# A change to a kernel

A Trainium2 kernel in Tile. Each change is traced through the code before it is run; then its result is given, and at the end why.

## The inputs

From the reference program:

~~~python
D_MODEL = 1024
BATCH = 1
SEQ = 256
DEPTH = 2
N_MIXERS = 2
N_ATTN_LAYERS = (DEPTH + 1) // 2
N_SSM_LAYERS = DEPTH // 2
D_FF = 2816
ATTN_HEADS = 16
ATTN_HEAD_DIM = 64
KV_RANK = 256
IDX_HEADS = 8
IDX_HEAD_DIM = 64
TOPK_MAX = 256
Q_BLOCK = 128
ATTN_Q_DIM = ATTN_HEADS * ATTN_HEAD_DIM
ATTN_IN = ATTN_Q_DIM + KV_RANK + IDX_HEADS * IDX_HEAD_DIM + IDX_HEAD_DIM + IDX_HEADS
SSM_INNER = 2 * D_MODEL
SSM_HEAD_DIM = 64
SSM_HEADS = SSM_INNER // SSM_HEAD_DIM
SSM_GROUPS = 4
SSM_STATE = 128
SSM_CONV = 4
SSM_CHUNK = 128
SSM_CONV_DIM = SSM_INNER + 2 * SSM_GROUPS * SSM_STATE
SSM_IN = SSM_INNER + SSM_CONV_DIM + SSM_HEADS
DEEPNORM_ALPHA = (2.0 * DEPTH) ** 0.25
DEEPNORM_BETA = (8.0 * DEPTH) ** -0.25
LN_EPS = 1e-5
RMS_EPS = 1e-6
kernel_name = 'hybrid_dsa_ssd_macaron_deepnorm'
~~~

The reference program's inputs, by name, type and shape:

~~~text
x: float32 [1, 256, 1024]
ln_g: float32 [2, 3, 1024]
ln_b: float32 [2, 3, 1024]
ffn1_w_in: float32 [2, 1024, 5632]
ffn1_w_out: float32 [2, 2816, 1024]
ffn2_w_in: float32 [2, 1024, 5632]
ffn2_w_out: float32 [2, 2816, 1024]
attn_w_in: float32 [1, 1024, 1864]
attn_kv_norm: float32 [1, 256]
attn_w_uk: float32 [1, 16, 64, 256]
attn_w_uv: float32 [1, 16, 256, 64]
attn_w_out: float32 [1, 1024, 1024]
ssm_w_in: float32 [1, 1024, 5152]
ssm_conv_w: float32 [1, 4, 3072]
ssm_conv_b: float32 [1, 3072]
ssm_dt_bias: float32 [1, 32]
ssm_a_log: float32 [1, 32]
ssm_d: float32 [1, 32]
ssm_norm_g: float32 [1, 2048]
ssm_w_out: float32 [1, 2048, 1024]
~~~

## The kernel

This version passes the check below. Parts that the changes do not touch are left out, as marked.

~~~python
from contextlib import ExitStack
import numpy as np
import concourse.bass as bass
import concourse.tile as tile
from concourse import mybir
from concourse._compat import with_exitstack
from concourse.masks import make_identity
F32 = mybir.dt.float32
F32R = mybir.dt.float32r
AF = mybir.ActivationFunctionType
ALU = mybir.AluOpType
AX = mybir.AxisListType
D = 1024
SEQ = 256
DEPTH = 2
DK = D // 128
FF = 2816
NJ = FF // 128
HEADS = 16
HD = 64
KVR = 256
IH = 8
TOPK = 64
INNER = 2048
SH = 32
SG = 4
ALPHA = (2.0 * DEPTH) ** 0.25
LN_EPS = 1e-5
RMS_EPS = 1e-6
MASKED = -1e30
TAKEN = -3e38
OQ, OC, OQI, OKI, OWI = 0, 1024, 1280, 1792, 1856
OZ, OXS, OB, OCC, ODT = 0, 2048, 4096, 4608, 5120
NA_ATTN = KVR + IH + HD
def chunk_units(cols, per):
    return [(k, min(per, DK - k), cols) for k in range(0, DK, per)]
def ffn_units(ws, wi, wo, wide, lag):
    def colblk(c0):
        return wi[:, c0:c0 + 128]
    def ktile(blk):
        n = blk.shape[1]
        return blk.reshape(DK, 128, n).transpose(1, 0, 2)
    def out_unit(j):
        ws.append(wo[j * 128:(j + 1) * 128])
# ... lines 45 to 55 left out
    for j in range(NJ - lag, NJ):
        out_unit(j)
def a_units(ws, blk, per):
    t = blk.reshape(DK, 128, -1).transpose(1, 0, 2)
    for k in range(0, DK, per):
        n = min(per, DK - k)
        ws.append(t[:, k:k + n].reshape(128, -1))
def b_units(ws, wi, c0, n):
    for c in range(c0, c0 + n * 128, 128):
        ws.append(wi[:, c:c + 128].reshape(DK, 128, 128).transpose(1, 0, 2).reshape(128, -1))
def attn_units(ws, wi, uk, uv, wo):
    blk = np.concatenate([wi[:, OC:OC + KVR], wi[:, OWI:OWI + IH], wi[:, OKI:OKI + HD]], axis=1)
    a_units(ws, blk, 3)
    a_units(ws, wi[:, OQ:OQ + 512], 2)
    b_units(ws, wi, OQI, 4)
    b_units(ws, wi, OQ + 512, 4)
    ukt = uk.transpose(2, 0, 1).reshape(KVR, HEADS * HD)
    uvt = uv.transpose(1, 0, 2).reshape(KVR, HEADS * HD)
    for w in (ukt, uvt):
        for r in range(2):
            ws.append(w[r * 128:(r + 1) * 128])
    for k in range(8):
        ws.append(wo[k * 128:(k + 1) * 128])
def ssd_units(ws, wi, wo):
    def zcol(g):
        return wi[:, OZ + g * 512:OZ + (g + 1) * 512]
    def out(g):
        for k in range(4 * g, 4 * g + 4):
            ws.append(wo[k * 128:(k + 1) * 128])
    blk = np.concatenate([wi[:, ODT:ODT + SH], zcol(0)], axis=1)
    a_units(ws, blk[:, :272], 3)
    a_units(ws, blk[:, 272:], 3)
    a_units(ws, zcol(1), 2)
    b_units(ws, wi, OB, 8)
    b_units(ws, wi, OXS, 4)
    for g in range(2):
        a_units(ws, zcol(g + 2), 2)
        b_units(ws, wi, OXS + (g + 1) * 512, 4)
    out(0)
    b_units(ws, wi, OXS + 3 * 512, 4)
    for g in range(1, SG):
        out(g)
WIDE = 2
LAG = 6
def all_units(v):
    ws = []
    ffn_units(ws, v['ffn1_w_in'][0], v['ffn1_w_out'][0], WIDE, LAG)
    attn_units(ws, v['attn_w_in'][0], v['attn_w_uk'][0], v['attn_w_uv'][0], v['attn_w_out'][0])
    ffn_units(ws, v['ffn2_w_in'][0], v['ffn2_w_out'][0], WIDE, LAG)
    ffn_units(ws, v['ffn1_w_in'][1], v['ffn1_w_out'][1], WIDE, LAG)
    ssd_units(ws, v['ssm_w_in'][0], v['ssm_w_out'][0])
    ffn_units(ws, v['ffn2_w_in'][1], v['ffn2_w_out'][1], WIDE, LAG)
    return ws
class Weights:
    def __init__(self, nc, raw_tile, split_pool, src, widths, slots, raws):
        self.nc, self.raw_tile, self.sp, self.src = nc, raw_tile, split_pool, src
        self.widths, self.slots, self.raws = widths, slots, raws
        self.offs = np.concatenate([[0], np.cumsum(np.array(widths) * 128)]).tolist()
        self.n = len(widths)
        self.loaded = self.made = self.done = 0
        self.raw, self.hl = {}, {}
    def load(self):
        u = self.loaded
        w = self.widths[u]
        t = self.raw_tile("raw")
        self.nc.sync.dma_start(t[:, :w], bass.AP(tensor=self.src.tensor, offset=self.offs[u],
                                                 ap=[[w, 128], [1, w]]))
        self.raw[u] = t
        self.loaded += 1
    def make(self, pool=False):
        nc, u = self.nc, self.made
        while self.loaded <= u:
            self.load()
        w = self.widths[u]
        raw = self.raw.pop(u)
        h = self.sp.tile([128, 1024], F32R, name=f"wh{u}", tag="wh", bufs=self.slots)
        lo = self.sp.tile([128, 1024], F32R, name=f"wl{u}", tag="wl", bufs=self.slots)
        nc.scalar.copy(h[:, :w], raw[:, :w])
        (nc.gpsimd if pool else nc.vector).tensor_sub(lo[:, :w], raw[:, :w], h[:, :w].bitcast(F32))
        self.hl[u] = (h, lo)
        self.made += 1
        self.prefetch()
    def prefetch(self):
        while self.loaded < self.n and self.loaded < self.made + self.raws:
            self.load()
    def pump(self, n=1, pool=False):
        while n and self.made < self.n and self.made < self.done + self.slots:
            self.make(pool)
            n -= 1
    def get(self, u):
        while self.made <= u:
            assert self.made < self.done + self.slots, (u, self.done)
            self.make()
        return self.hl[u]
    def retire(self, upto):
        while self.done < upto:
            self.hl.pop(self.done, None)
            self.done += 1
def head_banks(n, per):
    return [[b + p + 2 * i for i in range(per)] for b in range(0, n, 2 * per) for p in range(2)]
def bcast_rows(ap, off, n):
    return bass.AP(tensor=ap.tensor, offset=ap.offset + off, ap=[[0, 128], [1, n]])
@with_exitstack
def trunk_kernel(ctx: ExitStack, tc: tile.TileContext, widths, x, ln_g, ln_b, wts, kvg, convp,
                 dt_bias, a_log, d_skip, norm_g, out):
    nc = tc.nc
    SLOTS, RAWS = 10, 4
    consts = ctx.enter_context(tc.tile_pool(name="consts", bufs=1))
    ring = ctx.enter_context(tc.tile_pool(name="ring", bufs=1))
    wk = ctx.enter_context(tc.tile_pool(name="wk", bufs=1))
    dram = ctx.enter_context(tc.tile_pool(name="dram", bufs=1, space=bass.MemoryType.DRAM))
    psum = ctx.enter_context(tc.tile_pool(name="psum", bufs=1, space=bass.MemoryType.PSUM))
    ctx.enter_context(tc.manual_schedule())
    cnt = [0]
    def nm(s):
        cnt[0] += 1
        return f"{s}_{cnt[0]}"
    def f4(s):
        return wk.tile([128, 1024], F32, name=nm(s), tag="f4", bufs=12)
    def f2(s):
        return wk.tile([128, 512], F32, name=nm(s), tag="f2", bufs=9)
    def f1(s):
        return wk.tile([128, 256], F32, name=nm(s), tag="f1", bufs=6)
    def r2(s):
        return wk.tile([128, 512], F32R, name=nm(s), tag="r2", bufs=10)
    def tiny(s, n=32):
        return wk.tile([128, n], F32, name=nm(s), tag=f"tiny{n}", bufs=14 if n == 32 else 4)
    def consts_w(s):
        return wk.tile([128, 64], F32, name=nm(s), tag="sp" + s, bufs=1)
    def pmm():
        return psum.tile([128, 512], F32, name=nm("pmm"), tag="pmm", bufs=2)
    def ptr():
        return psum.tile([128, 512], F32, name=nm("ptr"), tag="ptr", bufs=2)
    W = Weights(nc, f4, ring, wts, widths, SLOTS, RAWS)
    xs_ = []
    for t in range(2):
        xt = consts.tile([128, D], F32, name=f"x{t}")
        nc.sync.dma_start(xt, x[0, t * 128:(t + 1) * 128, :])
        xs_.append(xt)
    for _ in range(RAWS):
        W.load()
    ident = consts.tile([128, 128], F32, name="ident")
    make_identity(nc, ident)
    tri = consts.tile([128, 128], F32, name="tri")
    nc.gpsimd.memset(tri, 1.0)
    nc.gpsimd.affine_select(tri, tri, pattern=[[1, 128]], compare_op=ALU.is_ge, fill=0.0,
                            base=0, channel_multiplier=-1)
    after = consts.tile([128, 128], F32, name="after")
    nc.gpsimd.memset(after, 1.0)
    nc.gpsimd.affine_select(after, after, pattern=[[-1, 128]], compare_op=ALU.is_gt, fill=0.0,
                            base=0, channel_multiplier=1)
    cbias = consts.tile([128, 128], F32, name="cbias")
    nc.gpsimd.memset(cbias, 0.0)
    nc.gpsimd.affine_select(cbias, cbias, pattern=[[-1, 128]], compare_op=ALU.is_ge, fill=MASKED,
                            base=0, channel_multiplier=1)
    mhalf = consts.tile([128, 1], F32, name="mhalf")
    nc.gpsimd.memset(mhalf, -0.5)
    kvg_sb = consts.tile([128, 2], F32, name="kvg_sb")
    nc.gpsimd.dma_start(kvg_sb, kvg)
    convp_sb = consts.tile([128, 5, 24], F32, name="convp_sb")
    nc.gpsimd.dma_start(convp_sb, convp)
    dtb = consts.tile([128, SH], F32, name="dtb")
    nc.gpsimd.dma_start(dtb, bcast_rows(dt_bias, 0, SH))
    al = consts.tile([128, SH], F32, name="al")
    nc.gpsimd.dma_start(al, bcast_rows(a_log, 0, SH))
    dsk = consts.tile([128, SH], F32, name="dsk")
    nc.gpsimd.dma_start(dsk, bcast_rows(d_skip, 0, SH))
    def rsqrt_pool(src, eps):
        n = src.shape[1]
        e = tiny("rse")
        nc.gpsimd.tensor_scalar(e[:, :n], src, float(eps), None, op0=ALU.add)
        o = tiny("rs")
        nc.gpsimd.tensor_tensor(o[:, :n], e[:, :n], mhalf.to_broadcast([128, n]) if n > 1 else mhalf, op=ALU.pow)
        return o[:, :n]
    def split_psum(H, L, ps):
        nc.scalar.copy(H, ps)
        nc.vector.tensor_sub(L, ps, H.bitcast(F32))
    def mm3(ps, lh, ll, rh, rl, first, last):
        nc.tensor.matmul(ps, lh, rh, start=first, stop=False)
        nc.tensor.matmul(ps, lh, rl, start=False, stop=False)
        nc.tensor.matmul(ps, ll, rh, start=False, stop=last)
    class XT:
        def __init__(self):
            self.H = wk.tile([128, DK, SEQ], F32R, name=nm("xTH"), tag="xTH", bufs=1)
            self.L = wk.tile([128, DK, SEQ], F32R, name=nm("xTL"), tag="xTL", bufs=1)
        def fill(self, t):
            for hf in range(2):
                ps = ptr()
                for i in range(4):
                    k = 4 * hf + i
                    nc.tensor.transpose(ps[:, i * 128:(i + 1) * 128], xs_[t][:, k * 128:(k + 1) * 128], ident)
                sl = (slice(None), slice(4 * hf, 4 * hf + 4), slice(t * 128, (t + 1) * 128))
                split_psum(self.H[sl], self.L[sl], ps.rearrange("p (k t) -> p k t", k=4))
    def load_ln(i):
        g, b = f4("lng"), f4("lnb")
        nc.gpsimd.dma_start(g, bcast_rows(ln_g, i * D, D))
        nc.gpsimd.dma_start(b, bcast_rows(ln_b, i * D, D))
        return g, b
    def layernorm(t, acc, c, gb):
        g, b = gb
        st = tiny("st", 16)
        for hf in range(2):
            sl = slice(hf * 512, (hf + 1) * 512)
            nc.vector.scalar_tensor_tensor(xs_[t][:, sl], acc[hf], c / ALPHA, xs_[t][:, sl],
                                           op0=ALU.mult, op1=ALU.add)
            nc.vector.bn_stats(st[:, hf * 6:hf * 6 + 6], xs_[t][:, sl])
        mv = tiny("mv", 16)
        nc.vector.bn_aggr(mv[:, :2], st[:, :12].rearrange("p (a b) -> p a b", a=2))
        rstd = rsqrt_pool(mv[:, 1:2], LN_EPS / ALPHA ** 2)
        for hf in range(2):
            sl = slice(hf * 512, (hf + 1) * 512)
            nc.vector.scalar_tensor_tensor(xs_[t][:, sl], xs_[t][:, sl], mv[:, 0:1], g[:, sl],
                                           op0=ALU.subtract, op1=ALU.mult)
            nc.vector.scalar_tensor_tensor(xs_[t][:, sl], xs_[t][:, sl], rstd, b[:, sl],
                                           op0=ALU.mult, op1=ALU.add)
    def accs(only=None):
        return {t: [psum.tile([128, 512], F32, name=nm("acc"), tag=f"acc{t}{h}", bufs=1) for h in range(2)]
                for t in range(2) if only in (None, t)}
    def proj_a(ps, xT, t, u0, n, per, retire, k0=0, k1=DK):
        for k in range(k0, k1):
            H, L = W.get(u0 + k // per)
            c = (k % per) * n
            sl = slice(t * 128, (t + 1) * 128)
            mm3(ps, xT.H[:, k, sl], xT.L[:, k, sl], H[:, c:c + n], L[:, c:c + n], k == 0, k == DK - 1)
            if retire and (k % per == per - 1 or k == DK - 1):
                W.retire(u0 + k // per + 1)
    def proj_b(ps, xT, u):
        H, L = W.get(u)
        for k in range(DK):
            c = slice(k * 128, (k + 1) * 128)
            mm3(ps, H[:, c], L[:, c], xT.H[:, k, :], xT.L[:, k, :], k == 0, k == DK - 1)
        W.retire(u + 1)
    def out_k(acc, t, lh, ll, u, first, last):
        H, L = W.get(u)
        for hf in range(2):
            c = slice(hf * 512, (hf + 1) * 512)
            mm3(acc[t][hf], lh, ll, H[:, c], L[:, c], first, last)
    def tail(acc, c, gb, ks, u, lhs, first, last):
        n = len(ks)
        nxt = None
        for t in range(2):
            for hf in range(2):
                for i, k in enumerate(ks):
                    H, L = W.get(u + i)
                    cs = slice(hf * 512, (hf + 1) * 512)
                    mm3(acc[t][hf], *lhs(k, t), H[:, cs], L[:, cs], first and i == 0, i == n - 1)
                    if t and hf:
                        W.retire(u + i + 1)
                        if i < n - 2:
                            W.pump(1, i % 2 == 1)
            if t and not last:
                nxt = XT()
                nxt.fill(0)
            layernorm(t, acc[t], c, gb)
            if not t:
                W.pump(8)
        return nxt
    def ffn(xT, u0, ln_i, last=False):
        W.raws = 7
        u = u0
        hH, hL = {}, {}
        for w in range(WIDE):
            hH[w], hL[w] = r2("hH"), r2("hL")
        def wide_post(t, w, ps):
            sil = f1("sil")
            nc.scalar.activation(sil, ps[:, :256], AF.Silu)
            h = f1("h")
            nc.vector.tensor_mul(h, ps[:, 256:], sil)
            return h
        def wide_tr(t, w, h):
            pt = ptr()
            for i in range(2):
                nc.tensor.transpose(pt[:, i * 128:(i + 1) * 128], h[:, i * 128:(i + 1) * 128], ident)
            v = pt[:, :256].rearrange("p (j t) -> p j t", j=2)
            sl = (slice(None), slice(None), slice(t * 128, (t + 1) * 128))
            split_psum(hH[w].rearrange("p (j t) -> p j t", j=2)[sl],
                       hL[w].rearrange("p (j t) -> p j t", j=2)[sl], v)
        pend = None
        for t in range(2):
            for w in range(WIDE):
                ps = pmm()
                proj_a(ps, xT, t, u + 4 * w, 512, 2, t == 1, 0, 5)
                if t == 0 and w == WIDE - 1:
                    xT.fill(1)
                proj_a(ps, xT, t, u + 4 * w, 512, 2, t == 1, 5)
                h = wide_post(t, w, ps)
                if pend:
                    wide_tr(*pend)
                pend = (t, w, h)
                if t:
                    W.pump(4)
        u += 4 * WIDE
        acc = accs()
        def lhs(j, t):
            s = slice((j % 2) * 256 + t * 128, (j % 2) * 256 + (t + 1) * 128)
            return hH[j // 2][:, s], hL[j // 2][:, s]
        for j in range(2 * WIDE, NJ):
            ps = pmm()
            proj_b(ps[:, :256], xT, u)
            if pend:
                wide_tr(*pend)
                pend = None
            W.pump(2)
            proj_b(ps[:, 256:], xT, u + 1)
            u += 2
            sil = f1("sil")
            nc.scalar.activation(sil, ps[:, :256], AF.Silu)
            h = f1("h")
            nc.vector.tensor_mul(h, ps[:, 256:], sil)
            if j % 2 == 0:
                hH[j // 2], hL[j // 2] = r2("hH"), r2("hL")
            s = slice((j % 2) * 256, (j % 2 + 1) * 256)
            nc.scalar.copy(hH[j // 2][:, s], h)
            nc.vector.tensor_sub(hL[j // 2][:, s], h, hH[j // 2][:, s].bitcast(F32))
            W.pump(2)
            if j >= LAG:
                jj = j - LAG
# ... lines 373 to 377 left out
        gb = load_ln(ln_i)
        return u + LAG, tail(acc, 0.5, gb, list(range(NJ - LAG, NJ)), u, lhs, False, last)
    def attention(xT, u, ln_i):
        qT = [f4("qT") for _ in range(2)]
        kiT = f1("kiT")
        cT = [r2("cT") for _ in range(2)]
        wsc = [tiny("wsc") for _ in range(2)]
        qv = [q.rearrange("p (k t) -> p k t", k=4) for q in qT]
# ... lines 386 to 400 left out
        def q_wide(t):
            ps = pmm()
            proj_a(ps, xT, t, uq, 512, 2, t == 1)
            qs[t] = f2("qs")
            nc.scalar.copy(qs[t], ps)
# ... lines 406 to 420 left out
        def q_tr(t):
            pt = ptr()
            for i in range(4):
                nc.tensor.transpose(pt[:, i * 128:(i + 1) * 128], qs[t][:, i * 128:(i + 1) * 128], ident)
            nc.scalar.copy(qv[0][:, :, t * 128:(t + 1) * 128], pt.rearrange("p (k t) -> p k t", k=4))
        def b_tile(dst, uu):
            ps = pmm()
            proj_b(ps[:, :256], xT, uu)
            nc.scalar.copy(dst, ps[:, :256])
            W.pump(1)
# ... lines 431 to 435 left out
        W.raws = 4
# ... lines 437 to 451 left out
        def scores(t):
            nk = 128 * (t + 1)
            sc = f1("sc")
            per = 512 // nk
            for hs in head_banks(IH, per):
                ps = ptr()
                for i, h in enumerate(hs):
                    p0 = (h % 2) * 64
                    nc.tensor.matmul(ps[:, i * nk:(i + 1) * nk],
                                     qiT[p0:p0 + 64, (h // 2) * 256 + t * 128:(h // 2) * 256 + (t + 1) * 128],
                                     kiT[p0:p0 + 64, :nk], start=True, stop=True)
                r = f2("ridx")
                nc.scalar.activation(r, ps, AF.Relu, scale=HD ** -0.5)
                for i, h in enumerate(hs):
                    if h == 0:
                        if t:
                            nc.vector.tensor_scalar(sc[:, :128], r[:, :128], wsc[t][:, 0:1], None, op0=ALU.mult)
                        nc.vector.scalar_tensor_tensor(sc[:, nk - 128:nk], r[:, nk - 128:nk], wsc[t][:, 0:1], cbias,
                                                       op0=ALU.mult, op1=ALU.add)
                    else:
                        nc.vector.scalar_tensor_tensor(sc[:, :nk], r[:, i * nk:(i + 1) * nk], wsc[t][:, h:h + 1],
                                                       sc[:, :nk], op0=ALU.mult, op1=ALU.add)
            score.append(sc)
        def topk(t, r0, r1):
            nk = 128 * (t + 1)
            sc = score[t]
            for r in range(r0, r1):
                m8 = tiny("m8")
                nc.vector.max(out=m8[:, :8], in_=sc[:, :nk])
                nc.vector.match_replace(out=sc[:, :nk], in_to_replace=m8[:, :8], in_values=sc[:, :nk],
                                        imm_value=TAKEN)
            if r1 == TOPK // 8:
                m = f1("mb")
                nc.vector.tensor_scalar(m[:, :nk], sc[:, :nk], -2e38, -MASKED, op0=ALU.is_gt, op1=ALU.mult)
                nc.vector.tensor_sub(m[:, nk - 128:nk], m[:, nk - 128:nk], cbias)
                mb.append(m)
        scores(0)
        scores(1)
        for i in range(4):
            topk(i // 2, 4 * (i % 2), 4 * (i % 2) + 4)
            b_tile(qv[1][:, i, :], u + i)
        u += 4
        kT = [f4("kT") for _ in range(2)]
        wk0, wk1 = W.get(u), W.get(u + 1)
        for m2 in range(4):
            ps = pmm()
            for i in range(2):
                m = 2 * m2 + i
                for r, (H, L) in enumerate((wk0, wk1)):
                    c = slice(m * 128, (m + 1) * 128)
                    rs = slice(r * 256, (r + 1) * 256)
                    mm3(ps[:, i * 256:(i + 1) * 256], H[:, c], L[:, c], cT[0][:, rs], cT[1][:, rs], r == 0, r == 1)
            nc.scalar.copy(kT[m2 // 2][:, (m2 % 2) * 512:(m2 % 2 + 1) * 512], ps)
        u += 2
        W.retire(u)
        v = [f4("v") for _ in range(2)]
        wv0, wv1 = W.get(u), W.get(u + 1)
        for t in range(2):
            for hf in range(2):
                ps = pmm()
                c = slice(hf * 512, (hf + 1) * 512)
                for r, (H, L) in enumerate((wv0, wv1)):
                    s = slice(r * 256 + t * 128, r * 256 + (t + 1) * 128)
                    mm3(ps, cT[0][:, s], cT[1][:, s], H[:, c], L[:, c], r == 0, r == 1)
                nc.scalar.copy(v[t][:, c], ps)
        u += 2
        W.retire(u)
        acc = accs(0)
        sums = [tiny("sums") for _ in range(2)]
        rsum = [tiny("rsum") for _ in range(2)]
        o = [f4("o") for _ in range(2)]
        oT, po = {}, {}
        def logits(t, hs):
            nk, per = 128 * (t + 1), len(hs)
            ps = pmm()
            for i, h in enumerate(hs):
                p0 = (h % 2) * 64
                hp = h // 2
                nc.tensor.matmul(ps[:, i * nk:(i + 1) * nk],
                                 qv[hp // 4][p0:p0 + 64, hp % 4, t * 128:(t + 1) * 128],
                                 kT[hp // 4][p0:p0 + 64, (hp % 4) * 256:(hp % 4) * 256 + nk],
                                 start=True, stop=True)
            lg = f2("lg")
            lv = lg.rearrange("p (h k) -> p h k", h=per)
            nc.vector.scalar_tensor_tensor(lv, ps.rearrange("p (h k) -> p h k", h=per), -(HD ** -0.5),
                                           mb[t][:, None, :nk].to_broadcast([128, per, nk]),
                                           op0=ALU.mult, op1=ALU.add)
            mx = tiny("mx")
            nc.vector.tensor_reduce(mx[:, :per], lv, axis=AX.X, op=ALU.min)
            return lg, lv, mx
        def exps(t, hs, lg, lv, mx):
            for i, h in enumerate(hs):
                nc.scalar.activation(lv[:, i, :], lv[:, i, :], AF.Exp, bias=mx[:, i:i + 1], scale=-1.0,
                                     accum_out=sums[t][:, h:h + 1])
        def p_tr(lg, lv, mx):
            pt = ptr()
            for i in range(4):
                nc.tensor.transpose(pt[:, i * 128:(i + 1) * 128], lg[:, i * 128:(i + 1) * 128], ident)
            pT = f2("pT")
            nc.scalar.copy(pT, pt)
            return pT
        def pv(t, hs, pT):
            hf = hs[0] // 8
            if hs[0] % 8 == 0:
                po[hf] = psum.tile([128, 512], F32, name=nm("po"), tag=f"acc1{hf}", bufs=1)
            for i, h in enumerate(hs):
                for kt in range(t + 1):
                    nc.tensor.matmul(po[hf][:, (h % 8) * 64:(h % 8 + 1) * 64],
                                     pT[:, (i * (t + 1) + kt) * 128:(i * (t + 1) + kt + 1) * 128],
                                     v[kt][:, h * 64:(h + 1) * 64], start=kt == 0, stop=kt == t)
            if hs[-1] % 8 == 7:
                s8 = slice(hf * 8, hf * 8 + 8)
                nc.vector.reciprocal(rsum[t][:, s8], sums[t][:, s8])
                nc.vector.tensor_mul(o[t][:, hf * 512:(hf + 1) * 512].rearrange("p (h d) -> p h d", h=8),
                                     po[hf].rearrange("p (h d) -> p h d", h=8),
                                     rsum[t][:, s8][:, :, None].to_broadcast([128, 8, 64]))
        def o_tr(t, hf):
            pt = ptr()
            for i in range(4):
                k = hf * 4 + i
                nc.tensor.transpose(pt[:, i * 128:(i + 1) * 128], o[t][:, k * 128:(k + 1) * 128], ident)
            oT[t, hf] = (r2("oH"), r2("oL"))
            split_psum(*oT[t, hf], pt)
        def lhs(k, t):
            s = slice((k % 4) * 128, (k % 4 + 1) * 128)
            H, L = oT[t, k // 4]
            return H[:, s], L[:, s]
        banks = [(t, hs) for t in range(2) for hs in head_banks(HEADS, 512 // (128 * (t + 1)))]
        lgs = {}
        lead = 2
        for i in range(len(banks) + lead):
            j = i - lead
            if j >= 0:
                pT = p_tr(*lgs.pop(j))
            if i < len(banks):
                lgs[i] = logits(*banks[i])
            if j >= 0:
                pv(*banks[j], pT)
            if i < len(banks):
                exps(*banks[i], *lgs[i])
            if i >= 4:
                W.pump(1)
            if j == 4:
                o_tr(0, 0)
            if j == 5:
                o_tr(0, 1)
        return u + 8, attn_tail(acc, load_ln(ln_i), u, lhs, o_tr)
    def attn_tail(acc, gb, u, lhs, o_tr):
        for hf in range(2):
            for k in range(8):
                H, L = W.get(u + k)
                cs = slice(hf * 512, (hf + 1) * 512)
                mm3(acc[0][hf], *lhs(k, 0), H[:, cs], L[:, cs], k == 0, k == 7)
            if hf == 0:
                o_tr(1, 0)
            else:
                o_tr(1, 1)
        layernorm(0, acc[0], 1.0, gb)
        W.pump(8)
        acc1 = accs(1)[1]
        for hf in range(2):
            for k in range(8):
                H, L = W.get(u + k)
                cs = slice(hf * 512, (hf + 1) * 512)
                mm3(acc1[hf], *lhs(k, 1), H[:, cs], L[:, cs], k == 0, k == 7)
                if hf:
                    W.retire(u + k + 1)
                    if k < 6:
                        W.pump(1, k % 2 == 1)
        nxt = XT()
        nxt.fill(0)
        layernorm(1, acc1, 1.0, gb)
        return nxt
    def ssd(xT, u, ln_i):
        zs = {}
        dtr = consts_w("dtr")
        dt, abc, acs = consts_w("dt"), tiny("abc"), {}
        adt = consts_w("adt")
        scr = dram.tile([2, SH, 128], F32, name="scr")
        def softplus():
            p = nc.gpsimd
            ab, r, rr, s = (consts_w(n) for n in ("ab", "r", "rr", "s"))
            e = ab
            p.tensor_scalar(ab, dtr, 0.0, None, op0=ALU.min)
            p.tensor_scalar(dt, dtr, 0.0, None, op0=ALU.max)
            p.tensor_sub(ab, ab, dt)
            nc.scalar.activation(e, ab, AF.Exp)
# ... lines 639 to 648 left out
            p.tensor_add(dt, dt, s)
            p.tensor_scalar(adt, dt, -1.0, None, op0=ALU.mult)
            for t in range(2):
                v = adt[:, t * 32:(t + 1) * 32]
                p.tensor_mul(v, v, abc)
        dend, eacs = tiny("dend"), tiny("eacs")
        def cumsums():
            pt = ptr()
            for t in range(2):
                v = adt[:, t * 32:(t + 1) * 32]
                nc.tensor.matmul(pt[:, t * 32:(t + 1) * 32], tri, v, start=True, stop=True)
                nc.tensor.matmul(pt[:32, 128 + t * 128:256 + t * 128], v, tri, start=True, stop=True)
            nc.tensor.matmul(pt[:, 64:96], after, adt[:, :32], start=True, stop=True)
            at = f1("at")
            nc.vector.tensor_copy(at[:32], pt[:32, 128:384])
            nc.gpsimd.dma_start(scr.rearrange("t h l -> h t l"), at[:32].rearrange("p (t l) -> p t l", t=2))
            for t in range(2):
                acs[t] = tiny("acs")
                nc.vector.tensor_copy(acs[t], pt[:, t * 32:(t + 1) * 32])
            nc.scalar.activation(dend, pt[:, 64:96], AF.Exp)
            nc.scalar.activation(eacs, pt[:, 32:64], AF.Exp)
        W.raws = 4
        for g in range(2):
            zs[g] = f4("zs")
        def z0(t):
            for c in range(2):
                ps = pmm()
                proj_a(ps[:, :272], xT, t, u + 3 * c, 272, 3, t == 1)
                if c == 0:
                    nc.vector.tensor_add(dtr[:, t * 32:(t + 1) * 32], ps[:, :32], dtb)
                    nc.scalar.activation(zs[0][:, t * 512:t * 512 + 240], ps[:, 32:272], AF.Silu)
                else:
                    nc.scalar.activation(zs[0][:, t * 512 + 240:t * 512 + 512], ps[:, :272], AF.Silu)
        def z_tok(g, t, uu, hook=None):
            ps = pmm()
            for k0 in (0, 4):
                if k0 and hook:
                    hook()
                proj_a(ps, xT, t, uu, 512, 2, t == 1, k0, k0 + 4)
                if k0:
                    nc.scalar.activation(zs[g][:, t * 512:(t + 1) * 512], ps, AF.Silu)
                yield
        z0(0)
        for _ in z_tok(1, 0, u + 6, lambda: xT.fill(1)):
            pass
        z0(1)
        softplus()
        W.pump(3)
        for _ in z_tok(1, 1, u + 6):
            pass
        u += 10
        bT, cTt = f4("bT"), f4("cTt")
        late = []
        def flush():
            while late:
                nc.scalar.activation(*late.pop(0), AF.Silu)
        def conv(ps, i, out_t):
            w = convp_sb
            a = f1("cv")
            nc.scalar.activation(a, ps[:, :256], AF.Identity, bias=w[:, 4, i:i + 1], scale=w[:, 3, i:i + 1])
            flush()
            for s in range(1, 4):
                nc.vector.scalar_tensor_tensor(a[:, s:], ps[:, :256 - s], w[:, 3 - s, i:i + 1], a[:, s:],
                                               op0=ALU.mult, op1=ALU.add)
            late.append((out_t, a))
        for i in range(8):
            ps = pmm()
            proj_b(ps[:, :256], xT, u + i)
            dst = bT if i < 4 else cTt
            conv(ps, 16 + i, dst[:, (i % 4) * 256:(i % 4 + 1) * 256])
            W.pump(2)
            if i == 5:
                cumsums()
        u += 8
        cbm = f4("cbm")
        btok = f2("btok")
        def b_tr():
            pt = ptr()
            for g in range(SG):
                nc.tensor.transpose(pt[:, g * 128:(g + 1) * 128], bT[:, g * 256:g * 256 + 128], ident)
            nc.scalar.copy(btok, pt)
        def cb(t):
            pt = ptr()
            for g in range(SG):
                c = slice(g * 256 + t * 128, g * 256 + (t + 1) * 128)
                nc.tensor.matmul(pt[:, g * 128:(g + 1) * 128], bT[:, c], cTt[:, c], start=True, stop=True)
            nc.vector.tensor_mul(cbm[:, t * 512:(t + 1) * 512].rearrange("p (g l) -> p g l", g=SG),
                                 pt.rearrange("p (g l) -> p g l", g=SG),
                                 tri[:, None, :].to_broadcast([128, SG, 128]))
        acc = accs()
        def hv(ap):
            return ap.rearrange("p (h d) -> p h d", h=8)
        def hb(ap, g):
            return ap[:, g * 8:(g + 1) * 8][:, :, None].to_broadcast([128, 8, 64])
        M, xsT, ngr = {}, {}, {}
        def decay_load(t, g):
            M[t, g] = f4("M")
            nc.gpsimd.dma_start(M[t, g], scr[t:t + 1, g * 8:(g + 1) * 8, :].rearrange("o h l -> o (h l)")
                                .to_broadcast([128, 1024]))
        def decay_seg(t, g):
            m = M[t, g]
            for h in range(8):
                hs = slice(h * 128, (h + 1) * 128)
                nc.vector.tensor_scalar(m[:, hs], m[:, hs], acs[t][:, g * 8 + h:g * 8 + h + 1], 0.0,
                                        op0=ALU.subtract, op1=ALU.min)
        def decay_exp(t, g):
            nc.scalar.activation(M[t, g], M[t, g], AF.Exp)
        def decay_cb(t, g):
            mv = M[t, g].rearrange("p (h l) -> p h l", h=8)
            nc.vector.tensor_mul(mv, mv, cbm[:, None, t * 512 + g * 128:t * 512 + (g + 1) * 128]
                                 .to_broadcast([128, 8, 128]))
        yT = {}
        def load_ng(g):
            ngr[g] = f2("ngr")
            nc.gpsimd.dma_start(ngr[g], bcast_rows(norm_g, g * 512, 512))
        def chain(g):
            y, xd, ss, st = {}, {}, {}, None
            def a(t):
                pt = ptr()
                for i in range(4):
                    nc.tensor.transpose(pt[:, i * 128:(i + 1) * 128], xsT[g][i][:, t * 128:(t + 1) * 128], ident)
                xd[t] = f2("xtok")
                nc.scalar.copy(xd[t], pt)
                y[t] = f2("xdt")
                nc.gpsimd.tensor_mul(hv(y[t]), hv(xd[t]), hb(dt[:, t * 32:(t + 1) * 32], g))
                nc.gpsimd.tensor_mul(hv(xd[t]), hv(xd[t]), hb(dsk, g))
            def diag(t):
                m = M.pop((t, g))
                py = ptr()
                for h in range(8):
                    nc.tensor.matmul(py[:, h * 64:(h + 1) * 64], m[:, h * 128:(h + 1) * 128],
                                     y[t][:, h * 64:(h + 1) * 64], start=True, stop=True)
                return py
            def gate(t, py):
                nc.vector.tensor_add(y[t], py, xd[t])
                nc.vector.tensor_mul(y[t], y[t], zs[g][:, t * 512:(t + 1) * 512])
            def square(t):
                ss[t] = tiny("ss")
                nc.scalar.activation(xd[t], y[t], AF.Square, accum_out=ss[t][:, 0:1])
            def root(t):
                nc.vector.tensor_scalar(ss[t][:, 1:2], ss[t][:, 0:1], 1.0 / 512, None, op0=ALU.mult)
                ss[t] = rsqrt_pool(ss[t][:, 1:2], RMS_EPS)
            def norm(t):
                nc.vector.scalar_tensor_tensor(y[t], y[t], ss[t], ngr[g], op0=ALU.mult, op1=ALU.mult)
            def y_tr(t):
                pt = ptr()
                for i in range(4):
                    nc.tensor.transpose(pt[:, i * 128:(i + 1) * 128], y[t][:, i * 128:(i + 1) * 128], ident)
                yT[g, t] = (r2("yH"), r2("yL"))
                split_psum(*yT[g, t], pt)
            nxt = g + 1 < SG
            flush()
            a(0)
            yield
            a(1)
            xe = f2("xe")
            nc.vector.tensor_mul(hv(xe), hv(y[0]), hb(dend, g))
            yield
            py = diag(0)
            pst = ptr()
            nc.tensor.matmul(pst, btok[:, g * 128:(g + 1) * 128], xe, start=True, stop=True)
            st = f2("st")
            nc.scalar.copy(st, pst)
            gate(0, py)
            if nxt:
                decay_load(0, g + 1)
            yield
            po = ptr()
            nc.tensor.matmul(po, cTt[:, g * 256 + 128:g * 256 + 256], st, start=True, stop=True)
# ... lines 818 to 828 left out
            root(1)
            yield
            if nxt:
                decay_seg(0, g + 1)
            norm(1)
            y_tr(0)
            yield
            if nxt:
                decay_seg(1, g + 1)
                decay_exp(0, g + 1)
                decay_exp(1, g + 1)
                load_ng(g + 1)
            y_tr(1)
            yield
            if nxt:
                decay_cb(0, g + 1)
                decay_cb(1, g + 1)
            yield
        def xs_tiles(g, uu):
            xsT[g] = []
            for i in range(4):
                ps = pmm()
                proj_b(ps[:, :256], xT, uu + i)
                o = wk.tile([128, 256], F32, name=nm("xsT"), tag="xsT", bufs=5)
                conv(ps, g * 4 + i, o)
                xsT[g].append(o)
                W.pump(1)
                yield
        def z_pieces(g, uu):
            zs[g] = f4("zs")
            for t in range(2):
                for _ in z_tok(g, t, uu):
                    W.pump(1)
                    yield
        def out_pieces(g, uu):
            for i in range(4):
                for t in range(2):
                    H, L = yT[g, t]
                    s = slice(i * 128, (i + 1) * 128)
                    out_k(acc, t, H[:, s], L[:, s], uu + i, g == 0 and i == 0, False)
                W.retire(uu + i + 1)
                W.pump(1)
                yield
        plan = [[(z_pieces, 2), (xs_tiles, 1)], [(z_pieces, 3), (xs_tiles, 2)],
                [(out_pieces, 0), (xs_tiles, 3)], [(out_pieces, 1), (out_pieces, 2)]]
        def fillers(g):
            nonlocal u
            for f, gg in plan[g]:
                uu = u
                u += 4
                yield from f(gg, uu)
        load_ng(0)
        decay_load(0, 0)
        decay_load(1, 0)
        for i, _ in enumerate(xs_tiles(0, u)):
            if i == 0:
                b_tr()
                decay_seg(0, 0)
                decay_seg(1, 0)
            if i == 1:
                cb(0)
                cb(1)
                decay_exp(0, 0)
                decay_exp(1, 0)
            if i == 2:
                decay_cb(0, 0)
                decay_cb(1, 0)
        u += 4
        for g in range(SG):
            c, f = chain(g), fillers(g)
            live = True
            while live:
                live = False
                for it in (f, c):
                    if next(it, 1) is None:
                        live = True
        def lhs(k, t):
            H, L = yT[SG - 1, t]
            s = slice(k * 128, (k + 1) * 128)
            return H[:, s], L[:, s]
        gb = load_ln(ln_i)
        return u + 4, tail(acc, 1.0, gb, list(range(4)), u, lhs, False, False)
    xT = XT()
    xT.fill(0)
    u, xT = ffn(xT, 0, 0)
    u, xT = attention(xT, u, 1)
    u, xT = ffn(xT, u, 2)
    u, xT = ffn(xT, u, 3)
    u, xT = ssd(xT, u, 4)
    u, _ = ffn(xT, u, 5, True)
    assert u == W.n, (u, W.n)
    for t in range(2):
        nc.sync.dma_start(out[0, t * 128:(t + 1) * 128, :], xs_[t])
_ARGS = ['x', 'ln_g', 'ln_b', 'wts', 'kvg', 'convp', 'dt_bias', 'a_log', 'd_skip', 'norm_g']
def kernel(**inputs):
    import concourse.bacc as _bacc
# ... lines 925 to 940 left out
    for name in _ARGS:
        a = np.ascontiguousarray(host[name])
        arrays[f"in_{name}_dram"] = a
        args.append(nc.dram_tensor(f"in_{name}_dram", a.shape, _mybir.dt.from_np(a.dtype),
                                   kind="ExternalInput").ap())
    args.append(nc.dram_tensor("out_0_dram", (1, SEQ, D), _mybir.dt.from_np(np.dtype('float32')),
# ... lines 947 to 952 left out
~~~

## The check

Each version is built for the chip and then run in the instruction-level simulator with its race detector on. The run must end, and the outputs must be finite and agree with the reference within bounds. A version can fail by a data race, a semaphore race, a deadlock, NaN or inf, wrong values, a read of memory that it has not written, or a refusal by the build. The simulator fills memory that was never written with NaN and refuses most reads of bytes that still belong to an earlier tile. Tile gives a tile its slot at its first write; tiles of one tag take their slots in the order in which the code first writes them, while other ready work may be reordered; a deadlock over slots is found when the kernel is built.

## Change 1, to the kernel above

~~~diff
--- before.py
+++ after.py
@@ -68,12 +68,13 @@
     a_units(ws, blk, 3)
     a_units(ws, wi[:, OQ:OQ + 512], 2)
     b_units(ws, wi, OQI, 4)
-    b_units(ws, wi, OQ + 512, 4)
+    b_units(ws, wi, OQ + 512, 2)
     ukt = uk.transpose(2, 0, 1).reshape(KVR, HEADS * HD)
     uvt = uv.transpose(1, 0, 2).reshape(KVR, HEADS * HD)
     for w in (ukt, uvt):
         for r in range(2):
             ws.append(w[r * 128:(r + 1) * 128])
+    b_units(ws, wi, OQ + 768, 2)
     for k in range(8):
         ws.append(wo[k * 128:(k + 1) * 128])
 def ssd_units(ws, wi, wo):
@@ -112,7 +113,7 @@
         self.widths, self.slots, self.raws = widths, slots, raws
         self.offs = np.concatenate([[0], np.cumsum(np.array(widths) * 128)]).tolist()
         self.n = len(widths)
-        self.loaded = self.made = self.done = 0
+        self.loaded = self.made = self.done = self.pool_every = 0
         self.raw, self.hl = {}, {}
     def load(self):
         u = self.loaded
@@ -131,6 +132,7 @@
         h = self.sp.tile([128, 1024], F32R, name=f"wh{u}", tag="wh", bufs=self.slots)
         lo = self.sp.tile([128, 1024], F32R, name=f"wl{u}", tag="wl", bufs=self.slots)
         nc.scalar.copy(h[:, :w], raw[:, :w])
+        pool = pool or (self.pool_every and u % self.pool_every == 0)
         (nc.gpsimd if pool else nc.vector).tensor_sub(lo[:, :w], raw[:, :w], h[:, :w].bitcast(F32))
         self.hl[u] = (h, lo)
         self.made += 1
@@ -151,8 +153,8 @@
         while self.done < upto:
             self.hl.pop(self.done, None)
             self.done += 1
-def head_banks(n, per):
-    return [[b + p + 2 * i for i in range(per)] for b in range(0, n, 2 * per) for p in range(2)]
+def head_banks(n, per, base=0):
+    return [[base + b + p + 2 * i for i in range(per)] for b in range(0, n, 2 * per) for p in range(2)]
 def bcast_rows(ap, off, n):
     return bass.AP(tensor=ap.tensor, offset=ap.offset + off, ap=[[0, 128], [1, n]])
 @with_exitstack
@@ -192,8 +194,8 @@
         xt = consts.tile([128, D], F32, name=f"x{t}")
         nc.sync.dma_start(xt, x[0, t * 128:(t + 1) * 128, :])
         xs_.append(xt)
-    for _ in range(RAWS):
-        W.load()
+        for _ in range(2):
+            W.load()
     ident = consts.tile([128, 128], F32, name="ident")
     make_identity(nc, ident)
     tri = consts.tile([128, 128], F32, name="tri")
@@ -279,12 +281,13 @@
             mm3(ps, xT.H[:, k, sl], xT.L[:, k, sl], H[:, c:c + n], L[:, c:c + n], k == 0, k == DK - 1)
             if retire and (k % per == per - 1 or k == DK - 1):
                 W.retire(u0 + k // per + 1)
-    def proj_b(ps, xT, u):
+    def proj_b(ps, xT, u, retire=True):
         H, L = W.get(u)
         for k in range(DK):
             c = slice(k * 128, (k + 1) * 128)
             mm3(ps, H[:, c], L[:, c], xT.H[:, k, :], xT.L[:, k, :], k == 0, k == DK - 1)
-        W.retire(u + 1)
+        if retire:
+            W.retire(u + 1)
     def out_k(acc, t, lh, ll, u, first, last):
         H, L = W.get(u)
         for hf in range(2):
@@ -310,7 +313,7 @@
             if not t:
                 W.pump(8)
         return nxt
-    def ffn(xT, u0, ln_i, last=False):
+    def ffn(xT, u0, ln_i, first=False, last=False):
         W.raws = 7
         u = u0
         hH, hL = {}, {}
@@ -330,20 +333,37 @@
             sl = (slice(None), slice(None), slice(t * 128, (t + 1) * 128))
             split_psum(hH[w].rearrange("p (j t) -> p j t", j=2)[sl],
                        hL[w].rearrange("p (j t) -> p j t", j=2)[sl], v)
-        pend = None
-        for t in range(2):
+        def wide(t, w, ps, k0, k1):
+            proj_a(ps, xT, t, u + 4 * w, 512, 2, t == 1, k0, k1)
+        pend = []
+        def finish(t, w, ps):
+            h = wide_post(t, w, ps)
+            if pend:
+                wide_tr(*pend.pop())
+            pend.append((t, w, h))
+        if first:
+            W.pump(2)
+            xT.fill(1)
+            W.pump(6)
             for w in range(WIDE):
-                ps = pmm()
-                proj_a(ps, xT, t, u + 4 * w, 512, 2, t == 1, 0, 5)
-                if t == 0 and w == WIDE - 1:
-                    xT.fill(1)
-                proj_a(ps, xT, t, u + 4 * w, 512, 2, t == 1, 5)
-                h = wide_post(t, w, ps)
-                if pend:
-                    wide_tr(*pend)
-                pend = (t, w, h)
-                if t:
-                    W.pump(4)
+                ps = [pmm(), pmm()]
+                for k in range(0, DK, 2):
+                    for t in range(2):
+                        wide(t, w, ps[t], k, k + 2)
+                for t in range(2):
+                    finish(t, w, ps[t])
+                W.pump(4)
+        else:
+            for t in range(2):
+                for w in range(WIDE):
+                    ps = pmm()
+                    wide(t, w, ps, 0, 5)
+                    if t == 0 and w == WIDE - 1:
+                        xT.fill(1)
+                    wide(t, w, ps, 5, DK)
+                    finish(t, w, ps)
+                    if t:
+                        W.pump(4)
         u += 4 * WIDE
         acc = accs()
         def lhs(j, t):
@@ -353,8 +373,7 @@
             ps = pmm()
             proj_b(ps[:, :256], xT, u)
             if pend:
-                wide_tr(*pend)
-                pend = None
+                wide_tr(*pend.pop())
             W.pump(2)
             proj_b(ps[:, 256:], xT, u + 1)
             u += 2
@@ -487,35 +506,45 @@
                 mb.append(m)
         scores(0)
         scores(1)
-        for i in range(4):
-            topk(i // 2, 4 * (i % 2), 4 * (i % 2) + 4)
-            b_tile(qv[1][:, i, :], u + i)
-        u += 4
         kT = [f4("kT") for _ in range(2)]
-        wk0, wk1 = W.get(u), W.get(u + 1)
-        for m2 in range(4):
+        v = [f4("v") for _ in range(2)]
+        uk, uv, uo = u + 2, u + 4, u + 8
+        def q_tile(i):
+            ps = pmm()
+            proj_b(ps[:, :256], xT, u + i if i < 2 else u + 4 + i, False)
+            nc.scalar.copy(qv[1][:, i, :], ps[:, :256])
+        def k_pair(m2):
             ps = pmm()
             for i in range(2):
                 m = 2 * m2 + i
-                for r, (H, L) in enumerate((wk0, wk1)):
+                for r in range(2):
+                    H, L = W.get(uk + r)
                     c = slice(m * 128, (m + 1) * 128)
                     rs = slice(r * 256, (r + 1) * 256)
                     mm3(ps[:, i * 256:(i + 1) * 256], H[:, c], L[:, c], cT[0][:, rs], cT[1][:, rs], r == 0, r == 1)
             nc.scalar.copy(kT[m2 // 2][:, (m2 % 2) * 512:(m2 % 2 + 1) * 512], ps)
-        u += 2
-        W.retire(u)
-        v = [f4("v") for _ in range(2)]
-        wv0, wv1 = W.get(u), W.get(u + 1)
-        for t in range(2):
-            for hf in range(2):
-                ps = pmm()
-                c = slice(hf * 512, (hf + 1) * 512)
-                for r, (H, L) in enumerate((wv0, wv1)):
-                    s = slice(r * 256 + t * 128, r * 256 + (t + 1) * 128)
-                    mm3(ps, cT[0][:, s], cT[1][:, s], H[:, c], L[:, c], r == 0, r == 1)
-                nc.scalar.copy(v[t][:, c], ps)
-        u += 2
-        W.retire(u)
+        def v_half(t, hf):
+            ps = pmm()
+            c = slice(hf * 512, (hf + 1) * 512)
+            for r in range(2):
+                H, L = W.get(uv + r)
+                s = slice(r * 256 + t * 128, r * 256 + (t + 1) * 128)
+                mm3(ps, cT[0][:, s], cT[1][:, s], H[:, c], L[:, c], r == 0, r == 1)
+            nc.scalar.copy(v[t][:, c], ps)
+        topk(0, 0, 4)
+        q_tile(0)
+        W.retire(u + 1)
+        W.pump(1, True)
+        topk(0, 4, 8)
+        q_tile(1)
+        W.retire(u + 2)
+        W.pump(1, True)
+        topk(1, 0, 4)
+        k_pair(0)
+        k_pair(1)
+        v_half(0, 0)
+        topk(1, 4, 8)
+        v_half(1, 0)
         acc = accs(0)
         sums = [tiny("sums") for _ in range(2)]
         rsum = [tiny("rsum") for _ in range(2)]
@@ -576,7 +605,22 @@
             s = slice((k % 4) * 128, (k % 4 + 1) * 128)
             H, L = oT[t, k // 4]
             return H[:, s], L[:, s]
-        banks = [(t, hs) for t in range(2) for hs in head_banks(HEADS, 512 // (128 * (t + 1)))]
+        def out_part(k, hf, t):
+            H, L = W.get(uo + k)
+            cs = slice(hf * 512, (hf + 1) * 512)
+            mm3(acc[t][hf], *lhs(k, t), H[:, cs], L[:, cs], k == 0, k == 7)
+        def out_both(k, t):
+            for hf in range(2):
+                out_part(k, hf, t)
+        def free_q():
+            W.retire(uo)
+            W.pump(2)
+        banks = [(t, hs) for hf in range(2) for t in range(2)
+                 for hs in head_banks(8, 512 // (128 * (t + 1)), 8 * hf)]
+        fill = [lambda: k_pair(2), lambda: k_pair(3), lambda: q_tile(2), lambda: q_tile(3),
+                lambda: v_half(0, 1), lambda: (v_half(1, 1), free_q())]
+        fill += [lambda k=k: out_both(k, 0) for k in range(8)]
+        fill_at = {1: 1, 2: 1, 3: 1, 4: 1, 5: 1, 6: 1, 9: 1, 10: 1, 11: 1, 12: 1, 13: 2}
         lgs = {}
         lead = 2
         for i in range(len(banks) + lead):
@@ -585,43 +629,35 @@
                 pT = p_tr(*lgs.pop(j))
             if i < len(banks):
                 lgs[i] = logits(*banks[i])
+            for _ in range(fill_at.get(i, 0)):
+                fill.pop(0)()
             if j >= 0:
                 pv(*banks[j], pT)
             if i < len(banks):
                 exps(*banks[i], *lgs[i])
             if i >= 4:
                 W.pump(1)
-            if j == 4:
-                o_tr(0, 0)
-            if j == 5:
-                o_tr(0, 1)
-        return u + 8, attn_tail(acc, load_ln(ln_i), u, lhs, o_tr)
-    def attn_tail(acc, gb, u, lhs, o_tr):
+            if j in (2, 6, 8):
+                o_tr(*{2: (0, 0), 6: (1, 0), 8: (0, 1)}[j])
+        gb = load_ln(ln_i)
+        for f in fill:
+            f()
+        layernorm(0, acc[0], 1.0, gb)
+        acc.update(accs(1))
+        for k in range(4):
+            out_both(k, 1)
+        o_tr(1, 1)
         for hf in range(2):
-            for k in range(8):
-                H, L = W.get(u + k)
-                cs = slice(hf * 512, (hf + 1) * 512)
-                mm3(acc[0][hf], *lhs(k, 0), H[:, cs], L[:, cs], k == 0, k == 7)
-            if hf == 0:
-                o_tr(1, 0)
-            else:
-                o_tr(1, 1)
-        layernorm(0, acc[0], 1.0, gb)
-        W.pump(8)
-        acc1 = accs(1)[1]
-        for hf in range(2):
-            for k in range(8):
-                H, L = W.get(u + k)
-                cs = slice(hf * 512, (hf + 1) * 512)
-                mm3(acc1[hf], *lhs(k, 1), H[:, cs], L[:, cs], k == 0, k == 7)
+            for k in range(4, 8):
+                out_part(k, hf, 1)
                 if hf:
-                    W.retire(u + k + 1)
-                    if k < 6:
-                        W.pump(1, k % 2 == 1)
+                    W.retire(uo + k + 1)
+                    if k < 7:
+                        W.pump(1, k == 5)
         nxt = XT()
         nxt.fill(0)
-        layernorm(1, acc1, 1.0, gb)
-        return nxt
+        layernorm(1, acc[1], 1.0, gb)
+        return uo + 8, nxt
     def ssd(xT, u, ln_i):
         zs = {}
         dtr = consts_w("dtr")
@@ -659,15 +695,16 @@
                 nc.tensor.matmul(pt[:, t * 32:(t + 1) * 32], tri, v, start=True, stop=True)
                 nc.tensor.matmul(pt[:32, 128 + t * 128:256 + t * 128], v, tri, start=True, stop=True)
             nc.tensor.matmul(pt[:, 64:96], after, adt[:, :32], start=True, stop=True)
+            nc.scalar.activation(dend, pt[:, 64:96], AF.Exp)
+            nc.scalar.activation(eacs, pt[:, 32:64], AF.Exp)
             at = f1("at")
             nc.vector.tensor_copy(at[:32], pt[:32, 128:384])
             nc.gpsimd.dma_start(scr.rearrange("t h l -> h t l"), at[:32].rearrange("p (t l) -> p t l", t=2))
             for t in range(2):
                 acs[t] = tiny("acs")
                 nc.vector.tensor_copy(acs[t], pt[:, t * 32:(t + 1) * 32])
-            nc.scalar.activation(dend, pt[:, 64:96], AF.Exp)
-            nc.scalar.activation(eacs, pt[:, 32:64], AF.Exp)
         W.raws = 4
+        W.pool_every = 3
         for g in range(2):
             zs[g] = f4("zs")
         def z0(t):
@@ -688,6 +725,8 @@
                 if k0:
                     nc.scalar.activation(zs[g][:, t * 512:(t + 1) * 512], ps, AF.Silu)
                 yield
+        W.pump(1, True)
+        W.pump(8)
         z0(0)
         for _ in z_tok(1, 0, u + 6, lambda: xT.fill(1)):
             pass
@@ -716,9 +755,9 @@
             proj_b(ps[:, :256], xT, u + i)
             dst = bT if i < 4 else cTt
             conv(ps, 16 + i, dst[:, (i % 4) * 256:(i % 4 + 1) * 256])
-            W.pump(2)
             if i == 5:
                 cumsums()
+            W.pump(2)
         u += 8
         cbm = f4("cbm")
         btok = f2("btok")
@@ -799,8 +838,10 @@
             nxt = g + 1 < SG
             flush()
             a(0)
+            decay_cb(0, g)
             yield
             a(1)
+            decay_cb(1, g)
             xe = f2("xe")
             nc.vector.tensor_mul(hv(xe), hv(y[0]), hb(dend, g))
             yield
@@ -839,10 +880,6 @@
                 decay_exp(1, g + 1)
                 load_ng(g + 1)
             y_tr(1)
-            yield
-            if nxt:
-                decay_cb(0, g + 1)
-                decay_cb(1, g + 1)
             yield
         def xs_tiles(g, uu):
             xsT[g] = []
@@ -883,16 +920,13 @@
         for i, _ in enumerate(xs_tiles(0, u)):
             if i == 0:
                 b_tr()
-                decay_seg(0, 0)
-                decay_seg(1, 0)
             if i == 1:
                 cb(0)
                 cb(1)
-                decay_exp(0, 0)
-                decay_exp(1, 0)
-            if i == 2:
-                decay_cb(0, 0)
-                decay_cb(1, 0)
+            if i >= 2:
+                decay_seg(i - 2, 0)
+        decay_exp(0, 0)
+        decay_exp(1, 0)
         u += 4
         for g in range(SG):
             c, f = chain(g), fillers(g)
@@ -907,15 +941,16 @@
             s = slice(k * 128, (k + 1) * 128)
             return H[:, s], L[:, s]
         gb = load_ln(ln_i)
+        W.pool_every = 0
         return u + 4, tail(acc, 1.0, gb, list(range(4)), u, lhs, False, False)
     xT = XT()
     xT.fill(0)
-    u, xT = ffn(xT, 0, 0)
+    u, xT = ffn(xT, 0, 0, first=True)
     u, xT = attention(xT, u, 1)
     u, xT = ffn(xT, u, 2)
     u, xT = ffn(xT, u, 3)
     u, xT = ssd(xT, u, 4)
-    u, _ = ffn(xT, u, 5, True)
+    u, _ = ffn(xT, u, 5, last=True)
     assert u == W.n, (u, W.n)
     for t in range(2):
         nc.sync.dma_start(out[0, t * 128:(t + 1) * 128, :], xs_[t])
~~~

### Trace

**Step 1. Hunks in order.**
- `attn_units`: units become q0, q1, uk0, uk1, uv0, uv1, q2, q3, wo0..7.
- `Weights`: adds `pool_every`; selected `lo` subtractions move to gpsimd (tags wh/wl, 10 slots).
- `head_banks` gains `base`. Two weight loads follow each x load.
- `proj_b` gains `retire`. `ffn` gains `first`, with two `pmm` banks open together and `pend` as a list.
- `attention`: `q_tile`, `k_pair`, `v_half`, a new `banks` order, `fill`, and the former `attn_tail` work inline. Touches f4, r2, tiny and the PSUM tags acc00..acc11.
- `ssd`: activations in `cumsums` move, pumps are added, and `decay_seg`, `decay_exp` and `decay_cb` move. One chain yield disappears.
- Calls: `first=True`, `last=True`, `acc.update`.

**Step 2. Weight order.** Does each reader name its unit? With u at q0, `uk, uv, uo = u + 2, u + 4, u + 8`. `q_tile(i)` takes `u + i if i < 2 else u + 4 + i`, giving u, u+1, u+6, u+7. The second `b_units` starts at `OQ + 768`, which is column 512+256, so q2 and q3 hold the right columns. The total stays 16 and the return is `uo + 8`. Consistent. The lines of `kernel` that pack the list are left out.

**Step 3. Ring slots in attention.** Is a unit made before a slot's old unit has its last use? After `q_tile(0)` done=u+1; after `q_tile(1)` done=u+2, so made can reach u+12. `W.get` goes to u+7 before `free_q`. That runs at i=6 after `v_half(1, 1)`; k_pair(2), k_pair(3), q_tile(2), q_tile(3), v_half(0,1) ran at i=1..5. `W.retire(uo)` therefore releases only spent units. Output units uo..uo+7 remain until `W.retire(uo + k + 1)`. For k=0..3 that retire happens only at hf=1, k=4, after `out_both(0..3, 1)`. Eight held units fit in ten slots.

**Step 4. First ffn.** `W.pump(2)` and `W.pump(6)` make units 0..7. For w=0, k=0,2,4,6 gives units 0..3 for t=0 and then t=1; only t=1 retires. The start flag is k==0 and the stop flag k==7, each in its own bank, so interleaving clears no other group's bits: the Trainium skill's PSUM page confines the clear to one bank's written quadrants. `finish` reads both banks before w=1 asks for them. Done=4 and `W.pump(4)` makes to 12, below 14; w=1 ends with done=8 and made 16. `pend` pops before it appends, and the last entry (1,1,h) is handled at the first j. All four hH/hL halves are filled before `lhs` reads them.

**Step 5. Bank order and data readiness.** `head_banks(8, 4, 0)` gives [0,2,4,6],[1,3,5,7]; t=1 gives [0,2],[1,3],[4,6],[5,7]. Base 8 repeats these, for 12 banks. Logits 0..5 need kT[0] and qv[0]; `k_pair(0)` and `k_pair(1)` wrote kT[0]. Logits 6, at i=6, need kT[1] (i=1,2) and qv[1] tiles 0..3 (last at i=4). pv(0..5) need v columns 0..511, written before the loop. pv(6), at i=8, needs the second half of v[0], from i=5; that of v[1] comes at i=6. Every read has its writer.

**Step 6. po and o_tr.** `po[hf]` is created at banks 0, 2, 6, 8, where `hs[0] % 8 == 0`, and evacuated at banks 1, 5, 7, 11, where `hs[-1] % 8 == 7`. So acc10 is read out at j=1 before the new tile at j=2. The sums read by `reciprocal` are the eight columns of s8, all written by earlier `exps`. o_tr(0,0) at j=2 follows j=1; (1,0) at 6 follows 5; (0,1) at 8 follows 7; (1,1) comes after the loop and bank 11. Closed.

**Step 7. fill.** `fill_at` totals 6+4+2=12 of 14 entries. out_both(0..3,0) run at i=9..12 with oT[0,0] from i=4. k=4,5 run at i=13 with oT[0,1] from i=10. k=6,7 run in `for f in fill`, then layernorm reads acc[0]. Do pv's starts damage acc00? They go to acc10/acc11, other banks. `acc.update(accs(1))` takes those after the last evacuation, and `out_part` sees the same dict. k=0..3 start and k=4..7 finish each hf in order.

**Step 8. Tags.** r2: cT 2 plus four oT pairs is 10 of 10, even if cT stayed. f4: qT 2, kT 2, v 2, o 2, raws 4 is 12 of 12. Could raws still be 7, since `q_tile` lost its pump? Lines after `W.raws = 4` are left out. If none made a unit, two pumps leave at most 5; at i=3 only o[0] exists, so 7+5=12, and the pumps from i=4 on, with `free_q` at i=6, lower it before o[1] at i=7. qiT, whatever its tag, ends in `scores`. `load_ln` follows the last kT and v reads. xTH has one slot; `XT()` is filled after `q_tile(3)`. tiny: wsc, sums, rsum six, plus at most three mx and one m8, under 14. PSUM is still 2+2+4 banks.

**Step 9. ssd start.** z units are 10: u..u+9, all used by t=0 before retirement; `get(u+9)` meets made<done+10. Pumping nine first is allowed. Gpsimd `tensor_sub` has SBUF operands only, and the old code already issued that form. Moving the two Exp reads in `cumsums` keeps `pt` read after its matmuls.

**Step 10. Decay path.** xs_tiles yields i=0..3. `decay_seg(0,0)` runs at 2, `decay_seg(1,0)` at 3, both exps after the loop, and `decay_cb(t,0)` in chain(0). cbm comes from `cb` at i=1, where `conv` has already flushed the final cTt tile. For g+1, seg and exp are in chain(g), cb in chain(g+1). `decay_cb(0, g)` precedes diag(0). `decay_cb(1, g)` is before the second yield; the t=1 body is partly left out, but comes after `po`. Each M is multiplied once.

**Step 11. Chain yields and slots.** The removed yield was last, so earlier rounds keep their pairing with the fillers; an exhausted generator returns 1 and the other continues. f4 at the worst: three zs, cTt, cbm, two M, four raws is 11, as bT ended in `cb`. yT occupies at most 8 of 10 r2 once out_pieces(0) runs. Gpsimd subtractions sit in program order behind DMAs whose producers are earlier, so no cycle forms.

**Step 12. Weighing.** No fault was found. The riskiest place is f4 at exactly 12 while raws drain; the pumps from i=4 on and `free_q` close it. Next is wo beside q2/q3 in the ring, closed by `W.retire(uo)` after the last v_half. The forecast is a pass, with residual doubt for left-out lines.

Verdict before the run: it passes the check (chance of passing: 88 in 100).

### Result

The version passed the check.

## Why change 1 passed

A near version read memory that it had not written, or went out of bounds:

~~~text
RuntimeError: Attempt to read data for sbuf tensor qT_199_2058 (id: 328) accessed memory that's potentially conflicting with
  - raw_188_2009 (line 176, id: 317)
~~~

From that version to this one:

~~~diff
--- before.py
+++ after.py
@@ -618,8 +618,8 @@
         banks = [(t, hs) for hf in range(2) for t in range(2)
                  for hs in head_banks(8, 512 // (128 * (t + 1)), 8 * hf)]
-        fill = [lambda: k_pair(2), lambda: k_pair(3), lambda: v_half(0, 1), lambda: v_half(1, 1),
-                lambda: q_tile(2), lambda: (q_tile(3), free_q())]
+        fill = [lambda: k_pair(2), lambda: k_pair(3), lambda: q_tile(2), lambda: q_tile(3),
+                lambda: v_half(0, 1), lambda: (v_half(1, 1), free_q())]
         fill += [lambda k=k: out_both(k, 0) for k in range(8)]
-        fill_at = {2: 1, 3: 1, 4: 1, 5: 1, 6: 1, 7: 1, 9: 1, 10: 1, 11: 1, 12: 1, 13: 2}
+        fill_at = {1: 1, 2: 1, 3: 1, 4: 1, 5: 1, 6: 1, 9: 1, 10: 1, 11: 1, 12: 1, 13: 2}
         lgs = {}
         lead = 2
~~~

The easiest place to break is the read of `qT[1]` in `logits`. Bank 6 is `(0, [8, 10, 12, 14])`, so `hp` runs 4..7 and all four tiles of `qv[1]` are read. The loop calls `logits(*banks[i])` before that trip's `fill.pop(0)()`, so every tile must be written by trip 5. Here `fill_at` starts at 1 and the list puts `lambda: q_tile(2), lambda: q_tile(3)` third and fourth: they run at i=3 and i=4. `q_tile(0)` and `q_tile(1)` run before the loop.

The near version started at 2 and put the two `v_half` calls ahead of `q_tile(2)` and `q_tile(3)`. `q_tile(2)` then ran at i=6, after that trip's `logits`, and `q_tile(3)` at i=7. Tiles 2 and 3 of `qv[1]` were read before any write. `qT` comes from `f4`, the tag that raw weights also use, so those bytes still belonged to an earlier tile. The message names exactly that pair of tiles, `qT_199_2058` and `raw_188_2009`; that the reader is a bank-6 matmul is likely, as no instruction is named.

Moving `v_half(0, 1)` and `v_half(1, 1)` to i=5 and i=6 is safe: `pv` of bank 6 runs at i=8. The deciding rule, that a read must follow the write in code order, comes from the code and the message.

On a chip. No chip run of this version is shown, and a pass in the simulator leaves that open.

The trace in hindsight. The forecast was right. Step 5 decided it: it sets logits 6 at i=6 against the four `qv[1]` tiles, "last at i=4", and `kT[1]` from i=1 and 2, and it places the `v` halves at i=5 and 6 before pv(6) at i=8. These recount correctly. Step 12 ranked `f4` occupancy as the riskiest place, while the near version failed on the order checked in step 5. Step 8 rested in part on left-out lines after `W.raws = 4`, and step 10 on the left-out part of `chain`. The pass settles both doubts for this build and simulator run: no slot deadlock arose in `f4`, and the hidden t=1 lines caused no fault.

To carry over. When deferred work is spread over the trips of a pipelined loop, list for each trip which slices the calls ahead of its fillers read, and check that the fillers writing them ran on earlier trips, since a filler in the same trip comes after those reads.
